# A change to a kernel

A Trainium2 kernel in raw Bass. Each change is traced through the code before it is run; then its result is given, and at the end why.

## The inputs

From the reference program:

~~~python
D_MODEL = 1024
BATCH = 1
SEQ = 512
DEPTH = 2
HEAD_DIM = 64
ATTN_HEADS = 8
ATTN_KV_HEADS = 2
ATTN_GROUP = ATTN_HEADS // ATTN_KV_HEADS
WINDOW = 128
ATTN_BLOCK = 128
ROPE_THETA = 10000.0
RET_HEADS = 4
RET_DK = 64
RET_DV = 64
RET_CHUNK = 128
GLA_HEADS = 4
GLA_DK = 32
GLA_DV = 64
GLA_CHUNK = 64
GLA_GATE_RANK = 16
GLA_GATE_NORMALIZER = 16.0
EPS = 1e-6
ATTN_W = ATTN_HEADS * HEAD_DIM
RET_W = RET_HEADS * RET_DV
GLA_W = GLA_HEADS * GLA_DV
D_MIX = ATTN_W + RET_W + GLA_W
IN_SIZES = (
    ATTN_HEADS * HEAD_DIM, ATTN_KV_HEADS * HEAD_DIM, ATTN_KV_HEADS * HEAD_DIM, ATTN_W,
    RET_HEADS * RET_DK, RET_HEADS * RET_DK, RET_HEADS * RET_DV, RET_W,
    GLA_HEADS * GLA_DK, GLA_HEADS * GLA_DK, GLA_HEADS * GLA_DV, GLA_W,
    GLA_GATE_RANK,
)
D_IN = sum(IN_SIZES)
IN_SPLITS = [int(s) for s in np.cumsum(IN_SIZES)[:-1]]
Q_BLOCK = 128
LN_EPS = 1e-5
RMS_EPS = 1e-5
N_BUCKETS = 32
MAX_DISTANCE = 2048
N_BIAS_COLS = 16
A_HEADS = 4
A_QK = 64
A_V = 128
D_V = 64
def setup_inputs(seed=0):
    out = dict(first_inputs(seed))
    for name, value in second_inputs(seed + 1).items():
        if name != "x":
            out[name + "_2"] = value
    return out
def setup_inputs(seed=0):
    import zlib
    import numpy as np
    out = dict(_drawn_inputs(seed))
    spreads = {}
    factors = {'pre_norm_gain': 3.238,
     'post_norm_gain': 5.763,
     'attn_sinks': 8.0,
     'gla_gate_b': 8.0,
     'gla_norm_gain': 7.901,
     'ev_lambda_2': 3.077,
     'ev_subln_2': 8.0,
     'od_cmp_pe_2': 7.821,
     'od_q_norm_2': 8.0,
     'od_kv_norm_2': 8.0,
     'ffn_conv_b_2': 8.0}
    for name, (base, spread) in spreads.items():
        noise = np.random.default_rng([zlib.crc32(name.encode()), seed]).standard_normal(out[name].shape)
        drawn = base * np.exp(spread * noise) if base else spread * noise
        out[name] = jnp.asarray(drawn.astype(out[name].dtype))
    for name, factor in factors.items():
        out[name] = (out[name] * factor).astype(out[name].dtype)
    return out
~~~

## The kernel

This version passes the check below. Parts that the changes do not touch are left out, as marked.

~~~python
from contextlib import ExitStack
import numpy as np
import concourse.bass as bass
from concourse import mybir
F32 = mybir.dt.float32
F32R = mybir.dt.float32r
I32 = mybir.dt.int32
ACT = mybir.ActivationFunctionType
ALU = mybir.AluOpType
AX = mybir.AxisListType
P = 128
T = 512
B = 128
NB = T // B
D = 1024
KD = D // P
# ... lines 17 to 38 left out
def constants():
# ... lines 40 to 49 left out
    ones = np.ones((P, P))
# ... lines 51 to 79 left out
        self.given, self.taken, self.last = {}, {}, None
        self.job = self.seg = self.turn = self.group = self.sq = self.step = 0
        self.emptied = {"act": 0, "dve": 0}
        self.first = self.depth = self.base = 0
    def signals(self, sem):
        self.given[id(sem)] = self.given.get(id(sem), 0) + 1
        self.last = (sem, self.given[id(sem)])
        return sem
    def after(self, sem, n=1):
# ... lines 89 to 94 left out
        self.first, self.depth, self.base = self.job, depth, base
    def bank(self):
        return self.base + (self.job - 1 - self.first) % self.depth
def build(nc, io, cst, out, stop=None):
    ctx = ExitStack()
    with ctx:
# ... lines 101 to 107 left out
        H = sb("H", [KD, T])
# ... lines 109 to 111 left out
        S = sb("S", [2, WIDEST])
        E = sb("E", [2, WIDEST])
        ends["end"] += 64
        ET = sb("ET", [2, WIDEST // B, B])
# ... lines 116 to 123 left out
        MATS = sb("MATS", [8, P])
# ... lines 125 to 139 left out
        TINY = sb("TINY", [160])
# ... lines 141 to 143 left out
        IDN, ROT64, ROT32, ONES_D, ONES_64, ONES_128, ONES_384, ONES_256 = (MATS[:, i, :] for i in range(8))
        EPS6, EPS5, ONE = TINY[:, 0:1], TINY[:, 1:2], TINY[:, 2:3]
        FREQ, LATE = TINY[:, 4:6], TINY[:, 6:7]
        NMAX, DEN, RDEN = TINY[:, 152:160], TINY[:, 104:112], TINY[:, 112:120]
        GLAG, LAM, LTMP = TINY[:, 14:16], TINY[:, 17:18], TINY[:, 20:24]
# ... lines 149 to 187 left out
        SQ4 = S.rearrange("p a t -> p (a t)")[:, 0:2048].rearrange("p (a t) -> p a t", a=4)
        RS4 = ET.rearrange("p a b q -> p (a b q)")[:, 0:2048].rearrange("p (a t) -> p a t", a=4)
# ... lines 190 to 200 left out
        def z(i, n=1):
            return Z[:, i, :] if n == 1 else Z[:, i:i + n, :].rearrange("p a t -> p (a t)")
# ... lines 203 to 210 left out
        def pair_e(r, a, n):
            return E_FLAT[:, 257 * (2 * r + a):257 * (2 * r + a) + n]
# ... lines 213 to 221 left out
        def sem(name):
            return ctx.enter_context(nc.semaphore(name))
        pe_step, act_step, dve_step = sem("pe_step"), sem("act_step"), sem("dve_step")
        pe_met, act_met, dve_met = sem("pe_met"), sem("act_met"), sem("dve_met")
        const_in, x_in, table_out, bias_in, stored = (sem(n) for n in ("const_in", "x_in", "table_out", "bias_in", "stored"))
        sum_ready, mean_ready, msq_ready, mean_sq, var_ready, row_ready, sq_taken, mean_kept = (
            sem(n) for n in ("sum_ready", "mean_ready", "msq_ready", "mean_sq", "var_ready", "row_ready", "sq_taken", "mean_kept"))
        mod_dve = sem("mod_dve")
        first_in, rows_in, c_ready, one_set = sem("first_in"), sem("rows_in"), sem("c_ready"), sem("one_set")
        loaded = [sem(f"loaded{i}") for i in range(SLOTS)]
        pair_loaded = [sem(f"pair_loaded{i}") for i in range(4)]
        w_hi, w_split, w_used, hi_ready, lo_ready = (sem(n) for n in ("w_hi", "w_split", "w_used", "hi_ready", "lo_ready"))
        acc_ready, acc_free_act, acc_free_dve = sem("acc_ready"), sem("acc_free_act"), sem("acc_free_dve")
        scores_ready, scores_free, max_ready = sem("scores_ready"), sem("scores_free"), sem("max_ready")
        exp_ready, probs_ready, turned, turn_free = sem("exp_ready"), sem("probs_ready"), sem("turned"), sem("turn_free")
        values_done, mix_free = sem("values_done"), sem("mix_free")
# ... lines 238 to 245 stand in the diff
        conv_ready, gelu_ready, cmp_ready = sem("conv_ready"), sem("gelu_ready"), sem("cmp_ready")
        side_dve, side_act = sem("side_dve"), sem("side_act")
        def cols(w, c0, n, k0=0, nk=KD):
            return (0, n, nk, w[k0 * P:(k0 + nk) * P, c0:c0 + n].rearrange("(k p) n -> p k n", p=P))
# ... lines 250 to 306 left out
        AQ, AK, RQ, RK, AG, RG, GG, GQ, GK, AV, RV, GV, GAT, BT, Q1, Q2, LA, TMP = (
# ... lines 308 to 391 left out
        def step(segs, values, dst, first, last, scale, sink=None, factor=None, late=False, mix=0):
            return dict(segs=segs, values=values, dst=dst, first=first, last=last, scale=scale, sink=sink,
                        factor=factor, late=late, mix=mix, keys=sum(n for _, n, _ in segs))
        def pairs(n_heads):
            return [(h, b) for h0 in range(0, n_heads, 2) for b in range(NB) for h in (h0, h0 + 1)]
# ... lines 397 to 399 left out
        def swa_pairs():
            got = []
            for t in range(4):
                for b in range(NB):
                    k0 = max(0, b - 1)
                    n = (b + 1 - k0) * B
                    got.append(dict(t=t, b=b, n=n, q=[half(AQ + t, h, b * B, B) for h in range(2)],
                                    k=[half(AK + t // 2, h, k0 * B, n) for h in range(2)], bias=WINDOW[:, 2 * B - n:2 * B],
# ... lines 408 to 414 stand in the diff
                for b in range(NB):
                    n = (b + 1) * B
                    for m, h in ((0, h0), (0, h0 + 1), (1, h0), (1, h0 + 1)):
                        t = 2 * m + h // 2
                        seg = ([(half(QA + t, h, b * B, B), half(KA + t, h, 0, n))], n, back(BFULL4[:, h, :], b * B + 127, n))
                        vals = [ztok(VA + h, kb, 0, P) for kb in range(b + 1)]
                        got.append(step([seg], vals, H[:, h, b * B:b * B + B], m == 0, m == 1, 64 ** -0.5,
                                        factor=LAM if m else None, mix=h % 2))
            for h in range(4):
                for b in range(NB):
# ... lines 425 to 433 left out
        def odd_steps():
            got = []
            for h0 in range(0, 8, 2):
                for b in range(NB):
                    n = (b + 1) * B
                    both = []
# ... lines 440 to 542 left out
        def _(pool):
# ... lines 544 to 563 left out
        def _(sp):
# ... lines 565 to 605 left out
        def _(pe):
            me = Side()
            mm = nc.tensor.matmul
# ... lines 609 to 618 left out
            def done(ins):
                ins.then_inc(me.signals(acc_ready), 1)
# ... lines 621 to 664 left out
            def linear(jobs, n_inputs, tail=None, meet=None):
# ... lines 666 to 669 left out
                for j in jobs:
# ... lines 671 to 709 left out
                    elif j["kind"] == "C":
                        if j["kv"] == 0 and j["h"] == 0:
                            pe.wait_ge(cmp_ready, me.after(cmp_ready))
                        for a, parts in enumerate(j["chunks"]):
                            w, nk = slot(parts)
                            for i in range(nk):
                                k = 8 * a + i
                                ins = mm(bank[:, 0:62], w[:, i, :], CMPIN[:, j["kv"], k, :], start=(k == 0), stop=(k == 15))
                    elif j["kv"] == 0:
                        w, nk = slot(j["chunks"][0])
                        for i in range(2):
                            ins = mm(bank[:, 0:62], w[:, i, :], H1[:, i, :], start=(i == 0), stop=(i == 1))
                    else:
                        w, nk = slot(j["chunks"][0])
                        for g in range(2):
                            for i in range(2):
                                ins = mm(bank[0:31, g * 64:g * 64 + 64], H1[:, i, 31 * g:31 * g + 31], w[:, i, 0:64],
                                         start=(i == 0), stop=(i == 1))
                    done(ins)
            def head_sums(ones, n, squares):
                for i in range(n):
                    bank = begin("act")
                    pe.wait_ge(sq_ready, squares + i + 1)
                    done(mm(bank, ones, SQ4[:, i, :], start=True, stop=True))
            def sums(ones, first, n, squares):
                bank = begin("act")
                for i in range(first, first + n):
                    pe.wait_ge(sq_ready, squares + i + 1)
                    ins = mm(bank, ones, STAT[:, i, :], start=(i == first), stop=(i == first + n - 1))
                done(ins)
            def score_bank():
# ... lines 741 to 753 left out
            def attention(steps, depth):
                n, base, turns = len(steps), me.step, {}
                _, es, ets = rings(depth)
                begun = [me.group]
                together = all(len(s["segs"]) == 1 for s in steps)
                def scores(i):
                    for parts, keys, _ in steps[i]["segs"]:
                        bank = wide_score_bank()
                        for a, (q, k) in enumerate(parts):
                            ins = mm(bank[:, 0:keys], q, k, start=(a == 0), stop=(a == len(parts) - 1))
                        ins.then_inc(me.signals(scores_ready), 1)
                def pair_scores(i):
                    both = [(*steps[i + h]["segs"][0][0:2], wide_score_bank()) for h in range(2)]
# ... lines 767 to 773 left out
                def turn(i):
                    pe.wait_ge(probs_ready, base + i + 1)
                    keys = steps[i]["keys"]
                    for c0 in range(0, keys, 4 * B):
# ... lines 778 to 783 left out
                        ins.then_inc(me.signals(turned), 1)
                        me.turn += 1
                    turns[i] = me.turn
                def values(i):
                    s = steps[i]
                    pe.wait_ge(turn_free, turns[i])
# ... lines 790 to 801 left out
                for i in range(0, n + depth + at_once - 1, at_once):
# ... lines 803 to 810 left out
                    for j in range(i - depth, i - depth + at_once):
                        if 0 <= j < n:
                            values(j)
                me.step += n
            def swa_lane(l):
                todo, n0 = swa_pairs(), 16 * l
                def scores(i):
                    u = todo[i]
                    if n0 + i:
                        pe.wait_ge(swa_free, n0 + i)
                    for a in range(2):
# ... lines 822 to 828 stand in the diff
                        for c in range(nb):
                            ins = nc.tensor.transpose(PS[:, 4, (a * nb + c) * B:(a * nb + c + 1) * B],
                                                      pair_e(i % 3, a, 2 * B)[:, c * B:c * B + B], IDN)
                    ins.then_inc(swa_turned, 1)
                def values(i):
                    u = todo[i]
                    nb = u["n"] // B
                    pe.wait_ge(swa_turn_free, n0 + i + 1)
                    if n0 + i:
                        pe.wait_ge(swa_mixed, n0 + i)
                    for c in range(nb):
                        for a in range(2):
                            ins = mm(PS[64 * a:64 * a + 64, 5, 0:B], u["values"][c], PAIR_ET[:, i % 3, a, c, :],
# ... lines 842 to 850 stand in the diff
                        values(i - 2)
                    yield
            def state_lane(l):
                def gate_logits():
                    pe.wait_ge(gla_to_pe, me.after(gla_to_pe))
                    bank = begin("dve")
                    for tt in range(NB):
                        ins = mm(bank[:, tt * B:tt * B + B], Z[0:17, GAT, tt * B:tt * B + B], GWB[l], start=True, stop=True)
                    done(ins)
                def running_sums():
                    pe.wait_ge(gla_to_pe, me.after(gla_to_pe))
                    bank = begin("act")
                    for a in range(NB):
                        ins = mm(bank[:, a * B:T], z(LA)[:, a * B:a * B + B], UPPER[:, 0:T - a * B], start=(a == 0),
                                 stop=(a == NB - 1), skip_group_check=True)
                    done(ins)
                def ret_score(n):
                    t, jb = RET_STEPS[n]
                    if 8 * l + n:
                        pe.wait_ge(ret_masked, 8 * l + n)
                    for a in range(2):
                        p = slice(64 * a, 64 * a + 64)
                        mm(PS[:, 2 + a, 0:T - jb * B], Z[p, RK + t, jb * B:jb * B + B], Z[p, RQ + t, jb * B:T],
                            start=True, stop=True).then_inc(ret_scores, 1)
                def ret_value(n):
                    t, jb = RET_STEPS[n]
                    pe.wait_ge(ret_masked, 8 * l + n + 1)
                    if jb == 0 and 2 * l + t:
                        pe.wait_ge(ret_mixed, 2 * l + t)
                    if jb == 0 and l and not t:
                        pe.wait_ge(gla_mixed, NB * l)
                    for a in range(2):
                        mm(PS[64 * a:64 * a + 64, 6, jb * B:T], ztok(RV + t, jb, 64 * a, 64), RET_E[jb % 2][:, a, 0:T - jb * B],
                            start=(jb == 0), stop=(jb == NB - 1), skip_group_check=True).then_inc(ret_values, 1)
# ... lines 885 to 901 left out
                def near(qb):
                    pe.wait_ge(*used[-2])
                    for c in range(16):
                        ins = mm(PS[:, 2 + len(used) % 2, 4 * c:4 * c + 4], GPROD[qb % 2][:, c, :], HEADS, start=True, stop=True)
                    ins.then_inc(gla_near, 1)
                    used.append((gla_weighed, NB * l + qb + 1))
                def gla_value(qb):
                    pe.wait_ge(gla_weighed, NB * l + qb + 1)
                    pe.wait_ge(*((gla_mixed, NB * l + qb) if qb else (ret_mixed, 2 * l + 2)))
                    for t in range(2):
                        for jb in range(qb + 1):
                            for a in range(2):
                                h = 2 * t + a
                                ins = mm(PS[64 * a:64 * a + 64, 6, t * B:t * B + B], ztok(GV + t, jb, 64 * a, 64),
# ... lines 916 to 951 stand in the diff
                if s == "mix" and l == 0:
                    pe.wait_ge(const_in, N_CONST[0])
                if s == "mod":
                    pe.wait_ge(first_in, C_IN)
                    bank = begin("act")
                    done(nc.tensor.transpose(bank[:, 0:56], VROWS[0:56, 0:P], IDN[0:56, 0:56]))
# ... lines 958 to 960 left out
                    for g, group in enumerate(VECTORS[1:], 1):
                        n = sum(n for _, n, _ in group)
                        bank = begin("act")
                        done(nc.tensor.transpose(bank[:, 0:n], VROWS[0:n, g * P:g * P + P], IDN[0:n, 0:n]))
# ... lines 965 to 1013 left out
        def _(act):
# ... lines 1015 to 1019 left out
            def take():
                me.emptied_by("act")
                act.wait_ge(acc_ready, me.job)
                return PS[:, me.bank(), :]
# ... lines 1024 to 1049 left out
            def weights(upto):
                while n_hi[0] < min(upto, len(chunks)):
                    raw, landed, _, _ = chunks[n_hi[0]]
# ... lines 1053 to 1123 left out
            def attention(steps, depth):
# ... lines 1125 to 1138 left out
                def collect(i):
# ... lines 1140 to 1143 left out
                    for c0 in range(0, s["keys"], 4 * B):
                        me.turn += 1
                        act.wait_ge(turned, me.turn)
                        nb = -(-min(4 * B, s["keys"] - c0) // B)
                        fn(ets[0:w, r, c0 // B:c0 // B + nb, :],
                            PS[0:w, 4 + (me.turn - 1) % 2, 0:nb * B].rearrange("p (a q) -> p a q", a=nb), ACT.Copy) \
                            .then_inc(me.signals(turn_free), 1)
                def mixed(i):
# ... lines 1152 to 1166 left out
            def swa_lane(l):
                todo, n0 = swa_pairs(), 16 * l
                def exps(i):
                    n = todo[i]["n"] + 1
                    act.wait_ge(swa_max, n0 + i + 1)
                    for a in range(2):
                        at = 2 * (i % 3) + a
                        fn(pair_e(i % 3, a, n), PAIR_S[:, i % 3, a, 0:n], ACT.Exp, bias=NMAX[:, at:at + 1], scale=1.0,
                            accum_out=DEN[:, at:at + 1]).then_inc(me.signals(swa_exp), 1)
                def collect(i):
                    nb = todo[i]["n"] // B
                    act.wait_ge(swa_turned, n0 + i + 1)
                    fn(PAIR_ET[:, i % 3, :, 0:nb, :], PS[:, 4, 0:2 * nb * B].rearrange("p (a b q) -> p a b q", a=2, b=nb), ACT.Copy) \
                        .then_inc(me.signals(swa_turn_free), 1)
                def mixed(i):
# ... lines 1182 to 1192 stand in the diff
            def state_lane(l):
                def log_decays():
                    me.emptied_by("dve")
                    act.wait_ge(gla_to_act, me.after(gla_to_act))
                    fn(z(TMP), z(TMP), ACT.Exp, scale=-1.0).then_inc(me.signals(act_step), 1)
                    act.wait_ge(*me.last)
                    fn(z(TMP), z(TMP), ACT.Ln, bias=ONE).then_inc(me.signals(gla_act), 1)
                def running_sums():
                    bank = take()
                    fn(z(BT), bank, ACT.Copy).then_inc(me.signals(acc_free_act), 1)
                def decays():
                    act.wait_ge(gla_to_act, me.after(gla_to_act))
                    fn(z(Q1)[:, B:T], z(Q1)[:, B:T], ACT.Exp).then_inc(me.signals(act_step), 1)
                    fn(z(Q2), z(Q2), ACT.Exp).then_inc(me.signals(act_step), 1)
                    fn(GK1, GK1, ACT.Exp).then_inc(me.signals(gla_act), 1)
                def ret_mix(t):
                    act.wait_ge(ret_values, 2 * (8 * l + 4 * t + 4))
                    fn(H[:, 4 + t, :], PS[:, 6, :], ACT.Copy).then_inc(me.signals(ret_mixed), 1)
                def within(qb):
                    act.wait_ge(keys_to_exp, me.after(keys_to_exp))
                    fn(GK2[qb % 2], GK2[qb % 2], ACT.Exp).then_inc(me.signals(keys_exp), 1)
                    act.wait_ge(gla_to_act, me.after(gla_to_act))
                    fn(GPROD[qb % 2], GPROD[qb % 2], ACT.Exp).then_inc(me.signals(gla_act), 1)
                def far(qb):
                    for jb in range(qb):
                        act.wait_ge(gla_far, 6 * l + (0, 0, 1, 3)[qb] + jb + 1)
                        fn(GS[jb], PS[:, 2 + ((0, 2, 5, 9)[qb] + jb) % 2, :], ACT.Copy).then_inc(me.signals(gla_far_free), 1)
                def gla_mix(qb):
                    act.wait_ge(gla_values, 2 * (NB * l + qb + 1))
# ... lines 1222 to 1261 stand in the diff
                        act.wait_ge(*me.last)
                    fn(SQ4[:, i, :], t, ACT.Square).then_inc(me.signals(sq_ready), 1)
                act.preload_act_table(ACT.Ln)
                for i in range(len(tiles)):
                    fn(RS4[:, i, :], take(), ACT.Ln, bias=eps).then_inc(me.signals(acc_free_act), 1)
                act.wait_ge(*me.last)
                fn(RS4[:, 0:len(tiles), :], RS4[:, 0:len(tiles), :], ACT.Exp, scale=-0.5).then_inc(me.signals(rstd_ready), 1)
            n_lows = 0
            for n_met, (s, l) in enumerate(stages, 1):
                me.begins(*((1, 7) if s == "mix" else (4 if s in LINEAR or s == "even_sub" else 2,)))
                if s == "even_in":
                    hankel(BFULL4, 0, 0, 511 - 127)
                    hankel(BWIN, 1, 4, 0)
                    hankel(BD4, 2, 8, 0)
# ... lines 1276 to 1281 left out
                if s == "mod":
# ... lines 1283 to 1289 left out
                    fn(VEC[:, 0:56], bank[:, 0:56], ACT.Copy).then_inc(me.signals(acc_free_act), 1)
# ... lines 1291 to 1302 left out
                    for group in VECTORS[1:]:
                        c0, n = group[0][0], sum(n for _, n, _ in group)
                        bank = take()
                        fn(VEC[:, c0:c0 + n], bank[:, 0:n], ACT.Copy).then_inc(me.signals(acc_free_act), 1)
                    for k in range(KD):
                        bank = take()
                        square(SQM[:, k % 2, :], bank, k, (sq_taken, k - 1))
                        fn(X[:, k, :], bank, ACT.Copy).then_inc(me.signals(acc_free_act), 1)
# ... lines 1311 to 1375 left out
        def _(dve):
            me = Side()
            tt, ts, stt = nc.vector.tensor_tensor, nc.vector.tensor_scalar, nc.vector.scalar_tensor_tensor
            vals = [0]
            def take():
                me.emptied_by("dve")
                dve.wait_ge(acc_ready, me.job)
                return PS[:, me.bank(), :]
# ... lines 1384 to 1507 left out
            def attention(steps, depth):
                n, base, lag = len(steps), me.step, 2 if depth > 3 else 1
                ss, es, _ = rings(depth)
# ... lines 1511 to 1522 left out
                def recips(i):
                    s, r = steps[i], i % depth
                    dve.wait_ge(exp_ready, base + i + 1)
                    nc.vector.reciprocal(RDEN[:, r:r + 1], DEN[:, r:r + 1]).then_inc(me.signals(dve_step), 1)
                    if s["late"]:
                        dve.wait_ge(*me.last)
                        tt(RDEN[:, r:r + 1], RDEN[:, r:r + 1], LATE, ALU.mult).then_inc(me.signals(dve_step), 1)
                    return me.last
# ... lines 1531 to 1536 left out
                def normalise(i, written):
                    s, r = steps[i], i % depth
                    e = es[:, r, 0:s["keys"]]
                    dve.wait_ge(*written)
                    if s["factor"] is None:
                        ts(e, e, RDEN[:, r:r + 1], None, ALU.mult).then_inc(me.signals(probs_ready), 1)
                    else:
                        ts(e, e, RDEN[:, r:r + 1], s["factor"], ALU.mult, ALU.mult).then_inc(me.signals(probs_ready), 1)
                for i in range(n + lag):
# ... lines 1546 to 1551 left out
                    if i >= lag:
                        normalise(i - lag, inverted)
                me.step += n
                vals[0] += n
            def swa_lane(l):
                todo, n0 = swa_pairs(), 16 * l
                def scaled(i):
                    u, r = todo[i], i % 3
                    n, h0 = u["n"], 8 * l + 2 * u["t"]
                    dve.wait_ge(swa_scores, 2 * (n0 + i + 1))
                    stt(PAIR_S[:, r, :, 0:n], PS[:, 0:2, 0:n], 64 ** -0.5, u["bias"].unsqueeze(1).broadcast_to([P, 2, n]),
                        ALU.mult, ALU.add).then_inc(me.signals(swa_free), 1)
                    nc.vector.tensor_copy(PAIR_S[:, r, :, n:n + 1], SINKS[:, h0:h0 + 2].unsqueeze(2)) \
                        .then_inc(me.signals(dve_step), 1)
# ... lines 1566 to 1584 stand in the diff
                    nc.vector.tensor_copy(GTMP[0:16, :], z(GAT)[0:16, :]).then_inc(me.signals(dve_step), 1)
                    dve.wait_ge(*me.last)
                    nc.vector.memset(z(GAT)[0:32, :], 1.0).then_inc(me.signals(dve_step), 1)
                    dve.wait_ge(*me.last)
                    nc.vector.tensor_copy(z(GAT)[0:16, :], GTMP[0:16, :]).then_inc(me.signals(gla_to_pe), 1)
                def gate_logits():
                    bank = take()
                    nc.vector.tensor_copy(z(LA), bank).then_inc(me.signals(acc_free_dve), 1)
                    dve.wait_ge(*me.last)
                    stt(z(TMP), z(LA), -1.0, z(LA), ALU.mult, ALU.max).then_inc(me.signals(gla_to_act), 1)
                    dve.wait_ge(*me.last)
                    ts(z(LA), z(LA), 0.0, None, ALU.min).then_inc(me.signals(dve_step), 1)
                def log_decays():
                    dve.wait_ge(gla_act, me.after(gla_act))
                    dve.wait_ge(*me.last)
                    tt(z(LA), z(LA), z(TMP), ALU.subtract).then_inc(me.signals(gla_to_pe), 1)
                    me.emptied_by("act")
                def masked(n):
                    t, jb = RET_STEPS[n]
                    w = T - jb * B
                    if n >= 2:
                        dve.wait_ge(ret_values, 2 * (8 * l + n - 1))
                    dve.wait_ge(ret_scores, 2 * (8 * l + n + 1))
                    dve.wait_ge(*me.last)
                    tt(RET_E[jb % 2][:, :, 0:w], PS[:, 2:4, 0:w], DECAY[:, 2 * t:2 * t + 2, 0:w], ALU.mult) \
                        .then_inc(me.signals(ret_masked), 1)
                def decays():
                    dve.wait_ge(acc_free_act, me.emptied["act"])
# ... lines 1613 to 1628 left out
                def decayed():
                    dve.wait_ge(gla_act, me.after(gla_act))
                    dve.wait_ge(*me.last)
                    tt(z(Q1)[:, B:T], z(Q1)[:, B:T], z(GQ)[:, B:T], ALU.mult).then_inc(me.signals(dve_step), 1)
                    tt(z(Q2), z(Q2), z(GQ), ALU.mult).then_inc(me.signals(dve_step), 1)
                    k0 = 0
                    for qb in range(1, NB):
                        tt(GK1[:, k0:k0 + qb * B], GK1[:, k0:k0 + qb * B], z(GK)[:, 0:qb * B], ALU.mult) \
                            .then_inc(me.signals(dve_step), 1)
                        k0 += qb * B
                def within(x):
                    return x.rearrange("p (a c) -> p c a", a=8).unsqueeze(3).broadcast_to([P, 16, 8, 16])
# ... lines 1641 to 1644 left out
                def exponents(qb):
                    bb = z(BT)[:, qb * B:qb * B + B]
                    dve.wait_ge(*me.last)
                    tt(GK2[qb % 2], BREF[:, 8 * qb:8 * qb + 8].unsqueeze(2).broadcast_to([P, 8, B]), heads(bb, 8), ALU.subtract) \
                        .then_inc(me.signals(keys_to_exp), 1)
                    tt(GPROD[qb % 2].rearrange("p c (a j) -> p c a j", a=8), within(bb), over(bb), ALU.subtract) \
                        .then_inc(me.signals(gla_to_act), 1)
                def operands(qb):
                    dve.wait_ge(*me.last)
                    for t, q in ((GQ1, Q1), (GQ2, Q2)):
                        if qb or q == Q2:
                            tt(t[qb % 2].rearrange("p (h i) -> p h i", h=4), heads(z(q)[:, qb * B:qb * B + B], 4),
                                HEADS.unsqueeze(2).broadcast_to([P, 4, B]), ALU.mult).then_inc(me.signals(dve_step), 1)
                    dve.wait_ge(keys_exp, me.after(keys_exp))
                    stt(GK2[qb % 2], GK2[qb % 2], 1.0, heads(z(GK)[:, qb * B:qb * B + B], 8), ALU.min, ALU.mult) \
                        .then_inc(me.signals(keys_ready), 1)
                def products_within(qb):
                    prod = GPROD[qb % 2].rearrange("p c (a j) -> p c a j", a=8)
                    qq, kk = (z(t)[:, qb * B:qb * B + B] for t in (GQ, GK))
                    dve.wait_ge(gla_act, me.after(gla_act))
                    stt(GPROD[qb % 2], GPROD[qb % 2], 1.0, heads(kk, 16), ALU.min, ALU.mult).then_inc(me.signals(dve_step), 1)
                    dve.wait_ge(*me.last)
                    tt(prod, prod, within(qq), ALU.mult).then_inc(me.signals(gla_to_pe), 1)
                def weigh(qb):
                    use = (0, 2, 5, 9)[qb] + qb
                    if qb:
                        dve.wait_ge(gla_values, 2 * (NB * l + qb))
                    dve.wait_ge(gla_own, NB * l + qb + 1)
# ... lines 1673 to 1675 left out
                    dve.wait_ge(gla_near, NB * l + qb + 1)
                    near = PS[:, 2 + (use + 1) % 2, 0:64].rearrange("p (c h) -> p h c", h=4)
                    for h in range(4):
                        tt(GTMP[:, h * B:h * B + B].rearrange("p (a c) -> p a c", a=8),
                            SUBM[:, 1, :].rearrange("p (a c) -> p a c", a=8),
                            near[:, h, :].unsqueeze(1).broadcast_to([P, 8, 16]), ALU.mult).then_inc(me.signals(dve_step), 1)
                    dve.wait_ge(*me.last)
# ... lines 1683 to 1728 stand in the diff
                rstd_known()
                dve.wait_ge(*me.last)
                for n, t in enumerate(tiles):
                    if gain is None:
                        tt(t, t, RS4[:, n, :], ALU.mult).then_inc(me.signals(dve_step), 1)
                    else:
                        stt(t, t, gain, RS4[:, n, :], ALU.mult, ALU.mult) \
                            .then_inc(me.signals(dve_step), 1)
                if gates:
                    dve.wait_ge(*me.last)
                    for t, g in zip(tiles, gates):
                        tt(t, t, g, ALU.mult).then_inc(me.signals(dve_step), 1)
            def angles():
                whole, parts = 12582912.0, (6.28125, 0.0019350051879882812, 3.01991605e-7)
                dve.wait_ge(*me.last)
                nc.vector.tensor_copy(z(29), z(22).bitcast(I32)).then_inc(me.signals(dve_step), 1)
                for n in range(2):
                    r, c, turns = z(23 + 3 * n), z(24 + 3 * n), z(25 + 3 * n)
                    dve.wait_ge(*me.last)
                    ts(r, z(29), FREQ[:, n:n + 1], None, ALU.mult).then_inc(me.signals(dve_step), 1)
                    dve.wait_ge(*me.last)
                    ts(turns, r, float(1 / (2 * np.pi)), whole, ALU.mult, ALU.add).then_inc(me.signals(dve_step), 1)
                    dve.wait_ge(*me.last)
                    ts(turns, turns, whole, None, ALU.subtract).then_inc(me.signals(dve_step), 1)
                    for part in parts:
                        dve.wait_ge(*me.last)
                        stt(r, turns, -part, r, ALU.mult, ALU.add).then_inc(me.signals(dve_step), 1)
                    dve.wait_ge(*me.last)
                    ts(r, r, 3.1415925, -3.1415925, ALU.min, ALU.max).then_inc(me.signals(dve_step), 1)
# ... lines 1758 to 1761 left out
                    ts(c, c, float(np.pi / 2), None, ALU.add).then_inc(me.signals(side_dve if n else dve_step), 1)
            for n_met, (s, l) in enumerate(stages, 1):
                me.begins(*((1, 7) if s == "mix" else (4 if s in LINEAR or s == "even_sub" else 2,)))
                if s == "setup":
                    dve.wait_ge(first_in, FIRST_IN)
                    nc.vector.memset(EPS6, 1e-6).then_inc(me.signals(dve_step), 1)
# ... lines 1768 to 1917 left out
~~~

## The check

Each version is built for the chip and then run in the instruction-level simulator with its race detector on. The run must end, and the outputs must be finite and agree with the reference within bounds. A version can fail by a data race, a semaphore race, a deadlock, NaN or inf, wrong values, a read of memory that it has not written, or a refusal by the build. The simulator fills memory that was never written with NaN and refuses most reads of bytes that still belong to an earlier tile. The race detector takes semaphore waits and drains, with what follows from them, as order. Queue order serves between TensorE's matmuls and transposes, except in the row-tile case below; on another engine it does not order a compute instruction's write after an earlier compute instruction's read, whatever the distance. It also counts as data races, when nothing orders them, two engines on one PSUM bank and 32-partition quadrant, reads included; two matmuls from different row tiles of one tiling mode into one bank and quadrant; and two Pool instructions in which different Q7 cores both read or both write the same 16 partitions, the cores being counted from each operand's start partition. A wait on an engine's compute instruction covers its earlier compute instructions. Most reads of SBUF or PSUM bytes last written under another tensor's name are refused, padding included.

## Change 1, to the kernel above

~~~diff
--- before.py
+++ after.py
@@ -238,8 +238,8 @@
         sq_ready, sq_used, rstd_ready, normed = sem("sq_ready"), sem("sq_used"), sem("rstd_ready"), sem("normed")
         gla_to_act, gla_to_pe, gla_act = sem("gla_to_act"), sem("gla_to_pe"), sem("gla_act")
         keys_to_exp, keys_exp, keys_ready = (sem(n) for n in ("keys_to_exp", "keys_exp", "keys_ready"))
-        swa_scores, swa_free, swa_max, swa_exp, swa_probs, swa_turned, swa_turn_free, swa_values, swa_mixed = (
-            sem(f"swa_{n}") for n in ("scores", "free", "max", "exp", "probs", "turned", "turn_free", "values", "mixed"))
+        swa_scores, swa_free, swa_max, swa_exp, swa_recip, swa_probs, swa_turned, swa_turn_free, swa_values, swa_mixed = (
+            sem(f"swa_{n}") for n in ("scores", "free", "max", "exp", "recip", "probs", "turned", "turn_free", "values", "mixed"))
         ret_scores, ret_masked, ret_values, ret_mixed = (sem(f"ret_{n}") for n in ("scores", "masked", "values", "mixed"))
         gla_far, gla_far_free, gla_own, gla_near, gla_weighed, gla_values, gla_mixed = (
             sem(f"gla_{n}") for n in ("far", "far_free", "own", "near", "weighed", "values", "mixed"))
@@ -408,7 +408,7 @@
                                     values=[ztok(AV, kb, 64 * (t // 2), 64) for kb in range(k0, b + 1)]))
             return got
         RET_STEPS = [(t, jb) for t in range(2) for jb in range(NB)]
-        MIX_ORDER = "ba" * 18 + "b" * 5
+        MIX_SLOTS = 18
         def even_steps():
             got = []
             for h0 in (0, 2):
@@ -822,7 +822,7 @@
                         mm(PS[:, a, 0:u["n"]], u["q"][a], u["k"][a], start=True, stop=True).then_inc(swa_scores, 1)
                 def turn(i):
                     nb = todo[i]["n"] // B
-                    pe.wait_ge(swa_probs, n0 + i + 1)
+                    pe.wait_ge(swa_probs, 2 * (n0 + i + 1))
                     if n0 + i:
                         pe.wait_ge(swa_turn_free, n0 + i)
                     for a in range(2):
@@ -842,9 +842,11 @@
                                      start=(c == 0), stop=(c == nb - 1))
                             if c == nb - 1:
                                 ins.then_inc(swa_values, 1)
-                for i in range(len(todo) + 2):
-                    if i < len(todo):
-                        scores(i)
+                scores(0)
+                yield
+                for i in range(MIX_SLOTS):
+                    if i + 1 < len(todo):
+                        scores(i + 1)
                     if 0 <= i - 1 < len(todo):
                         turn(i - 1)
                     if i >= 2:
@@ -916,36 +918,58 @@
                                          GS[jb][:, h * B:h * B + B], start=(jb == 0), stop=(jb == qb), skip_group_check=True)
                                 if jb == qb and t:
                                     ins.then_inc(gla_values, 1)
+                ret_score(0)
+                yield
                 gate_logits()
-                yield
-                for n in range(len(RET_STEPS)):
-                    if n == 2:
-                        running_sums()
-                    ret_score(n)
-                    if n:
-                        ret_value(n - 1)
-                    yield
-                ret_value(len(RET_STEPS) - 1)
+                ret_score(1)
+                yield
+                ret_value(0)
+                ret_score(2)
+                yield
+                ret_value(1)
+                ret_score(3)
+                ret_value(2)
+                ret_score(4)
+                yield
+                running_sums()
+                ret_value(3)
+                ret_score(5)
+                ret_value(4)
+                ret_score(6)
+                yield
+                ret_value(5)
+                ret_score(7)
+                yield
+                ret_value(6)
+                yield
+                ret_value(7)
+                yield
                 for qb in range(NB):
+                    if qb:
+                        gla_value(qb - 1)
                     pe.wait_ge(keys_ready, me.after(keys_ready))
                     far(qb)
                     own(qb)
                     yield
                     pe.wait_ge(gla_to_pe, me.after(gla_to_pe))
                     near(qb)
+                    if qb == NB - 1:
+                        head_sums(ONES_64, 2, n_sq)
+                    yield
                     if qb < NB - 1:
                         yield
-                    gla_value(qb)
-                    yield
-                    if qb == NB - 2:
-                        head_sums(ONES_64, 2, n_sq)
-                        yield
+                gla_value(NB - 1)
                 head_sums(ONES_64, 2, n_sq + 2)
                 yield
             def mixers(l):
-                lanes = {"a": swa_lane(l), "b": state_lane(l)}
-                for lane in MIX_ORDER:
-                    next(lanes[lane], None)
+                window, state = swa_lane(l), state_lane(l)
+                next(window)
+                next(state)
+                for _ in range(MIX_SLOTS):
+                    next(window)
+                    next(state)
+                for _ in state:
+                    pass
             for n_met, (s, l) in enumerate(stages, 1):
                 me.begins(*((1, 7) if s == "mix" else (4 if s in LINEAR or s == "even_sub" else 2,)))
                 n_sq = squares_before(s, l)
@@ -1182,11 +1206,20 @@
                     t, b = todo[i]["t"], todo[i]["b"]
                     act.wait_ge(swa_values, 2 * (n0 + i + 1))
                     fn(H[:, t, b * B:b * B + B], PS[:, 5, 0:B], ACT.Copy).then_inc(me.signals(swa_mixed), 1)
-                for i in range(len(todo) + 2):
+                def normalise(i):
+                    n, r = todo[i]["n"], i % 3
+                    act.wait_ge(swa_recip, n0 + i + 1)
+                    for a in range(2):
+                        e = pair_e(r, a, n)
+                        fn(e, e, ACT.Copy, scale=RDEN[:, 2 * r + a:2 * r + a + 1]).then_inc(me.signals(swa_probs), 1)
+                for i in range(MIX_SLOTS):
+                    if 0 <= i - 1 < len(todo):
+                        normalise(i - 1)
                     if i < len(todo):
                         exps(i)
                     if 0 <= i - 1 < len(todo):
                         collect(i - 1)
+                    yield
                     if i >= 2:
                         mixed(i - 2)
                     yield
@@ -1222,40 +1255,40 @@
                     fn(H[:, 6:8, qb * B:qb * B + B], PS[:, 6, 0:2 * B].rearrange("p (a i) -> p a i", a=2), ACT.Copy) \
                         .then_inc(me.signals(gla_mixed), 1)
                 yield
-                for n in range(len(RET_STEPS)):
-                    if n == 0:
-                        log_decays()
-                    elif n == 2:
-                        running_sums()
-                    elif n == 5:
-                        ret_mix(0)
-                        decays()
-                    elif n == 6:
-                        within(0)
+                log_decays()
+                yield
+                yield
+                running_sums()
+                yield
+                ret_mix(0)
+                decays()
+                yield
+                within(0)
+                yield
+                yield
+                ret_mix(1)
+                yield
+                for qb in range(1, NB):
+                    within(qb)
                     yield
-                for qb in range(NB):
-                    if qb == 0:
-                        ret_mix(1)
-                    else:
-                        gla_mix(qb - 1)
-                    if qb + 1 < NB:
-                        within(qb + 1)
+                    yield
+                    gla_mix(qb - 1)
                     far(qb)
                     yield
-                    if qb < NB - 1:
-                        yield
-                    yield
-                    if qb == NB - 2:
-                        head_squares([H[:, 4 + t, :] for t in range(2)], EPS6)
-                        yield
+                head_squares([H[:, 4 + t, :] for t in range(2)], EPS6)
+                yield
                 gla_mix(NB - 1)
                 head_squares([H[:, 6 + t, :] for t in range(2)], EPS6)
                 weights(at_split[0] + 2)
                 yield
             def mixers(l):
-                lanes = {"a": swa_lane(l), "b": state_lane(l)}
-                for lane in MIX_ORDER:
-                    next(lanes[lane], None)
+                window, state = swa_lane(l), state_lane(l)
+                for _ in range(MIX_SLOTS):
+                    next(window)
+                    next(state)
+                    next(window)
+                for _ in state:
+                    pass
             def head_squares(tiles, eps):
                 for i, t in enumerate(tiles):
                     if i < 2:
@@ -1566,19 +1599,16 @@
                     dve.wait_ge(*me.last)
                     nc.vector.tensor_reduce(NMAX[:, 2 * r:2 * r + 2], PAIR_S[:, r, :, 0:n + 1], AX.X, ALU.max, negate=True) \
                         .then_inc(me.signals(swa_max), 1)
-                def normalise(i):
-                    n, r = todo[i]["n"], i % 3
+                def recips(i):
+                    r = i % 3
                     dve.wait_ge(swa_exp, 2 * (n0 + i + 1))
-                    nc.vector.reciprocal(RDEN[:, 2 * r:2 * r + 2], DEN[:, 2 * r:2 * r + 2]).then_inc(me.signals(dve_step), 1)
-                    dve.wait_ge(*me.last)
-                    for a in range(2):
-                        e = pair_e(r, a, n)
-                        ts(e, e, RDEN[:, 2 * r + a:2 * r + a + 1], None, ALU.mult).then_inc(me.signals(swa_probs if a else dve_step), 1)
-                for i in range(len(todo) + 2):
+                    nc.vector.reciprocal(RDEN[:, 2 * r:2 * r + 2], DEN[:, 2 * r:2 * r + 2]).then_inc(me.signals(swa_recip), 1)
+                for i in range(MIX_SLOTS):
                     if i < len(todo):
                         scaled(i)
-                    if 0 <= i - 1 < len(todo):
-                        normalise(i - 1)
+                    yield
+                    if i < len(todo):
+                        recips(i)
                     yield
             def state_lane(l):
                 def gate_input():
@@ -1683,46 +1713,57 @@
                     tt(GS[qb], GS[qb], GTMP, ALU.add).then_inc(me.signals(gla_weighed), 1)
                 gate_input()
                 yield
-                for n in range(len(RET_STEPS)):
-                    if n == 0:
-                        gate_logits()
-                    elif n == 2:
-                        log_decays()
-                    elif n == 4:
-                        decays()
-                    elif n == 5:
-                        exponents(0)
-                    elif n == 6:
-                        decayed()
-                    elif n == 7:
-                        operands(0)
-                        products_within(0)
-                    masked(n)
+                masked(0)
+                yield
+                gate_logits()
+                masked(1)
+                yield
+                masked(2)
+                masked(3)
+                log_decays()
+                yield
+                masked(4)
+                masked(5)
+                yield
+                decays()
+                masked(6)
+                yield
+                exponents(0)
+                masked(7)
+                yield
+                decayed()
+                operands(0)
+                yield
+                products_within(0)
+                yield
+                for qb in range(NB - 1):
+                    exponents(qb + 1)
                     yield
-                dve.wait_ge(ret_values, 2 * (8 * l + 8))
-                for qb in range(NB):
-                    if qb + 1 < NB:
-                        exponents(qb + 1)
-                    yield
-                    if qb + 1 < NB:
-                        operands(qb + 1)
-                        products_within(qb + 1)
-                        yield
+                    operands(qb + 1)
+                    if qb == 0:
+                        dve.wait_ge(ret_values, 2 * (8 * l + 8))
                     weigh(qb)
                     yield
-                    if qb == NB - 2:
-                        dve.wait_ge(swa_mixed, 16 * (l + 1))
-                        for k in range(4):
-                            tt(H[:, k, :], H[:, k, :], z(AG + k), ALU.mult).then_inc(me.signals(dve_step), 1)
-                        head_scaled([H[:, 4 + t, :] for t in range(2)], None, [z(RG + t) for t in range(2)])
-                        yield
+                    products_within(qb + 1)
+                    yield
+                dve.wait_ge(swa_mixed, 16 * (l + 1))
+                for k in range(4):
+                    tt(H[:, k, :], H[:, k, :], z(AG + k), ALU.mult).then_inc(me.signals(dve_step), 1)
+                yield
+                weigh(NB - 1)
+                head_scaled([H[:, 4 + t, :] for t in range(2)], None, [z(RG + t) for t in range(2)])
                 weights(at_split[0] + 2)
                 head_scaled([H[:, 6 + t, :] for t in range(2)], GLAG[:, l:l + 1], [z(GG + t) for t in range(2)])
                 yield
             def mixers(l):
-                lanes = {"a": swa_lane(l), "b": state_lane(l)}
-                for lane in MIX_ORDER:
-                    next(lanes[lane], None)
+                window, state = swa_lane(l), state_lane(l)
+                next(state)
+                for _ in range(MIX_SLOTS):
+                    next(window)
+                    next(state)
+                    next(window)
+                for _ in state:
+                    pass
             def head_scaled(tiles, gain, gates=None):
                 for _ in tiles:
                     me.emptied_by("act")
~~~

### Trace

1. The hunks, in order.
   - Semaphores: `swa_recip` is added.
   - `MIX_ORDER` is replaced by `MIX_SLOTS = 18`.
   - PE window `turn`: waits `swa_probs` at 2*(n0+i+1). The PE window loop issues `scores(0)` up front and `scores(i + 1)` in slot i, touching PSUM banks 0, 1, 4 and 5.
   - PE `state_lane`: hand-ordered `ret_score`/`ret_value` (banks 2, 3, 6), `running_sums`, and `gla_value` moved into the next qb. PE `mixers` runs in slots.
   - ACT window: new `normalise` on `pair_e` and RDEN, two yields per slot. ACT `state_lane` is reordered, with `mixers` in slots.
   - DVE window: `recips` replaces `normalise`, two yields per slot. DVE `state_lane` puts `masked` earlier and reorders the gla work.

2. Do the generators ever run dry under the bare `next`? PE window yields 1 + 18 and is called 1 + 18 times. ACT and DVE windows yield 36 and are called 36 times. PE state yields 8, then 3+3+3+2, then 1, giving 20; it is called 19 times and then drained. ACT state yields 8 + 9 + 1 + 1 = 19, called 18 times and drained. DVE state yields 9 + 9 + 1 + 1 = 20, called 19 times and drained. No StopIteration arises, and all sixteen units are handled: `values(15)` and `mixed(15)` fall at i=17.

3. New access: ACT `fn(e, e, ACT.Copy, scale=RDEN[...])`. The engine takes a per-partition [P,1] scale, per the Trainium skill's ScalarE page, and the operands are all SBUF. Who wrote e and RDEN? `exps(i)` increments `swa_exp` twice; `recips(i)` waits 2*(n0+i+1) and then increments `swa_recip`; `normalise` waits n0+i+1. Both reads are ordered, the same-engine read of e through the DVE round trip included. Two increments per unit match 2*(n0+i+1) in `turn`.

4. Reuse at distance three. Can `exps(3)` overwrite `pair_e(0)` too early? ACT `collect(0)` waited `swa_turned` 1, whose transposes waited for both `normalise(0)` increments. Can `recips(3)` overwrite RDEN slot 0 while `normalise(0)` reads it? It waits for `exps(3)`, issued on ACT after `normalise(0)`, and such a wait covers earlier instructions. `scaled(3)` writes PAIR_S and NMAX slot 0 after `recips(0)` waited on `exps(0)`. `exps(3)` writes DEN after `swa_max` 4, which follows `recips(0)` on DVE. All close.

5. Place the state segments in slots (0-based), since the three queues now advance differently.
   - PE, before slot 0: `scores(0)`, `ret_score(0)`. Slot s starts with `scores(s+1)`, `turn(s-1)`, `values(s-2)`; then state: slot 0 gate_logits, rs1; slot 1 rv0, rs2; slot 2 rv1, rs3, rv2, rs4; slot 3 running_sums, rv3, rs5, rv4, rs6; slot 4 rv5, rs7.
   - ACT: slot s is `normalise(s-1)`, `exps(s)`, `collect(s-1)`; then state; then `mixed(s-2)`. State: slot 0 empty, slot 1 log_decays, slot 2 empty, slot 3 running_sums, slot 4 `ret_mix(0)` and decays.
   - DVE: gate_input first. Slot s is `scaled(s)`, state, `recips(s)`. State: slot 0 masked0; slot 1 gate_logits, masked1; slot 2 masked2, masked3, log_decays; slot 3 masked4, masked5; slot 4 decays, masked6.

6. Slots 0 to 2 for l=0. PE slot 0 `scores(1)` waits `swa_free` 1 from `scaled(0)`. PE slot 1 `turn(0)` needs `swa_probs` 2 from ACT slot 1's `normalise(0)`, which needs `recips(0)` at the end of DVE slot 0. ACT `log_decays` in slot 1 needs DVE `gate_logits` in slot 1, which needs the PE job of slot 0. PE slot 2: rv1 needs `ret_masked` 2, rs3 needs 3 (masked2), rv2 needs 3, and rs4 needs 4 (masked3). masked3 waits `ret_values` 4, which is rv0 and rv1, and `ret_scores` 8, rs3; all are issued before rs4. These progress.

7. Slot 3 on PE: `scores(4)` needs `scaled(3)`. `turn(2)` needs `normalise(2)`, first in ACT slot 3. `values(1)` needs `swa_turn_free` 2 and `swa_mixed` 1, which is `mixed(0)` at the end of ACT slot 2, fed by `values(0)` in PE slot 2. `running_sums` needs the second `gla_to_pe`, from DVE slot 2. rv3 needs `ret_masked` 4; rs5 needs 5, masked4, which waits `ret_values` 6 (through rv2) and rs4. These progress.

8. Next in PE slot 3 is `ret_value(4)`. `RET_STEPS[4]` is (t, jb) = (1, 0), so `if jb == 0 and 2 * l + t: pe.wait_ge(ret_mixed, 2 * l + t)` emits `ret_mixed` >= 1 for l=0. Can some ACT instruction reached by then give it? The only printed increment is `ret_mix`: `fn(H[:, 4 + t, :], PS[:, 6, :], ACT.Copy).then_inc(me.signals(ret_mixed), 1)`, first called in ACT slot 4. Its own wait is `ret_values` >= 8, met by rv0 to rv3.

9. What stands before `ret_mix(0)` on the ACT queue? In `mixers`, `next(window)` precedes `next(state)`. Slot 4's window part runs `collect(3)`: `act.wait_ge(swa_turned, n0 + i + 1)` with i=3, so `swa_turned` >= 4. Each PE `turn` gives one increment. Turns 0, 1 and 2 lie in PE slots 1, 2 and 3, which totals 3. The fourth is `turn(3)`, in PE slot 4, behind `ret_value(4)` on the PE queue.

10. Could the slot count be off by one? PE's preliminary `next(window)` consumes only `scores(0)`; loop index i=3 still contains `turn(2)`. PE's preliminary `next(state)` consumes `ret_score(0)`, so the fifth segment, with `ret_value(4)`, is slot 3. ACT has no preliminary state call, its first segment is a bare yield, and `ret_mix(0)` is its fifth segment, slot 4. The cycle stands: PE `ret_value(4)` waits for ACT `ret_mix(0)`; ACT is held in `collect(3)` waiting for PE `turn(3)`; `turn(3)` is queued after `ret_value(4)`. A semaphore wait holds its issuing queue, and TensorE's pull-ahead covers only LDWEIGHTS, so `turn(3)` cannot pass. Timing does not matter.

11. The earlier order for comparison: `ret_value(4)` stood in the seventh state segment (gate_logits first, then n=5), and ACT's `ret_mix(0)` in its seventh too. With "ba" pairs, ACT had by then only `collect(4)` behind it, needing `turn(4)` in PE's sixth window segment, ahead of the wait. The constant 1 for `ret_mixed` was thus reachable there; pulling `ret_value(4)` forward broke that.

12. Remaining places, briefly. The t=1 copy `ret_mix(1)` in ACT slot 7 needs rv7 from PE slot 6, which would be fine. `gla_value(0)` in PE slot 10 needs `weigh(0)` from DVE slot 9 and `ret_mixed` 2 from ACT slot 7, also fine. DVE slot 17 waits `swa_mixed` 16, given at the end of ACT slot 17, behind `head_squares`, whose printed part needs nothing from later DVE work. No race is found ahead of the slot-3 stop: bank 6 is protected by the very wait that hangs, and banks 2 and 3 alternate through `ret_masked`.

13. Weighing: the cycle in steps 8 to 10 is certain on every schedule and met in the first mixing layer, at window unit 3. The new ACT normalise closes. The forecast is that the version stops with PE waiting on `ret_mixed` and ACT on `swa_turned`: a deadlock.

Verdict before the run: it deadlocks (chance of passing: 3 in 100).

### Result

The version deadlocked.

~~~text
DeadlockException: Deadlock detected!
simulate(): machine quiescent with 41 timeline(s) still parked — deadlock:
  core 0 I-11836: parked on SemWait { wait: SyncWait { sync_type: semaphore, id: 165, ant_name: Some("swa_turned"), wait_mode: sem_ge_imm, wait_value: Some(4), wait_reg: None }, receive_overhead_ns: 8 }
  core 0 I-16278: parked on SemWait { wait: SyncWait { sync_type: semaphore, id: 171, ant_name: Some("ret_values"), wait_mode: sem_ge_imm, wait_value: Some(10), wait_reg: None }, receive_overhead_ns: 11 }
[cut]
~~~

## Trying a fix

Step 10 found it: `swa_turned` 4 parks ACT's `collect(3)`; `ret_values` 10 parks DVE's `masked(6)`, awaiting `ret_value(4)`. `ret_mix(0)` must precede `collect(3)`. Separately, `weigh(NB - 1)` before the first gated `head_scaled` lets ACT's final `head_squares` overwrite `RS4` while DVE reads it; swap them.

~~~diff
--- before.py
+++ after.py
@@ -1260,6 +1260,6 @@
                 yield
                 running_sums()
-                yield
                 ret_mix(0)
+                yield
                 decays()
                 yield
@@ -1751,6 +1751,6 @@
                     tt(H[:, k, :], H[:, k, :], z(AG + k), ALU.mult).then_inc(me.signals(dve_step), 1)
                 yield
+                head_scaled([H[:, 4 + t, :] for t in range(2)], None, [z(RG + t) for t in range(2)])
                 weigh(NB - 1)
-                head_scaled([H[:, 4 + t, :] for t in range(2)], None, [z(RG + t) for t in range(2)])
                 weights(at_split[0] + 2)
                 head_scaled([H[:, 6 + t, :] for t in range(2)], GLAG[:, l:l + 1], [z(GG + t) for t in range(2)])
~~~

In ACT slot 3, `ret_mix(0)` needs only `ret_value(3)`, already ahead of PE's wait. The first `head_scaled` needs PE's slot-17 sums, which do not need `weigh(3)`; `gla_value(3)` then orders the `RS4` rewrite after its DVE reads. No count changes. The main remaining risk is the `ret_values` 16 wait moved behind `exponents(1)`: if a left-out buffer is shared there, a race may show. Chance of passing: 77 in 100.

The patched version passed the check.

The run confirms that the deadlock is gone; the patched version was not run on a chip. It cures the cycle, and only `ret_mix(0)` leaves its planned slot. "`ret_mix(0)` must precede `collect(3)`" is too strong: queuing `ret_value(4)` after `turn(3)` would also open the cycle. The `weigh(NB - 1)` swap gives up that call's place ahead of the first `head_scaled`. No run tested either hunk alone, so the second is unproven.

## Why change 1 failed

The deciding rule is the code's queue order with blocking semaphore waits. The Trainium skill's TensorE page keeps MATMULs in program order, with only LDWEIGHTS pulled ahead, so a chip would hang too.

Before the change, the PE turn that ACT needed ahead of `ret_mix(0)` was already queued in front of PE's `ret_mixed` wait.

The trace in hindsight. Steps 8 to 10 decided it, and they hold.

Step 12 is false where it says "banks 2 and 3 alternate through `ret_masked`": each `ret_score` writes both banks, `PS[:, 2 + a, ...]`, and `ret_masked` serialises the steps.

Step 12 also missed a likely second fault, the `RS4` overwrite that the patched version guards against. No run showed it, and `rstd_known` is left out. In the kernel before the change, the first `head_scaled` came ahead of the last `weigh`, whose signal led through `gla_value(3)` to ACT's rewrite.

To carry over. When hand-interleaved lanes on several in-order queues are resequenced, take each wait moved earlier and each signal moved later, find the producer's slot, and list what its own queue must finish first, checking that none of that needs, directly or through other queues, anything queued behind the wait. Check also each instruction moved behind a signal that used to cover it.
